# Moving the last two modulation turns into the first mLSTM head on another PSUM bank, and splitting a weight-rounding step around a PSUM evacuation

A Trainium2 kernel in raw Bass, reviewed for correctness before it was run.

## The reference

~~~python
import jax, jax.numpy as jnp
from jax import lax
import numpy as np
D_MODEL = 1024
BATCH = 1
SEQ = 512
DEPTH = 1
DEC_BATCH = 8
DEC_SEQ = 1
PAST_LEN = 2048
PAGE_SIZE = 128
ATT_HEADS = 8
ATT_HEAD_DIM = 64
ATT_WIDTH = ATT_HEADS * ATT_HEAD_DIM
MOBA_BLOCK = 256
MOBA_TOPK = 3
ATT_QUERY_CHUNK = 64
M_HEADS = 4
M_WIDTH = D_MODEL
M_V_DIM = M_WIDTH // M_HEADS
M_QK_DIM = M_V_DIM // 2
M_QK_WIDTH = M_HEADS * M_QK_DIM
M_CONV = 4
M_CHUNK = 64
NORM_EPS = 1e-6
NEG_SCORE = -1e30
COLUMN_WIDTHS = (ATT_WIDTH, ATT_WIDTH, ATT_WIDTH, ATT_WIDTH, 2 * M_QK_WIDTH, M_WIDTH, M_WIDTH, M_WIDTH,
                 2 * M_HEADS, D_MODEL, D_MODEL)
kernel_name = "moba_mlstm_gated_parallel_decoder_step"
F32 = jnp.float32
def rms_norm(x, g):
    xf = x.astype(F32)
    y = xf * lax.rsqrt(jnp.mean(xf * xf, axis=-1, keepdims=True) + NORM_EPS)
    return (y * g.astype(F32)).astype(x.dtype)
def split_columns(z):
    parts, start = [], 0
    for w in COLUMN_WIDTHS:
        parts.append(z[..., start:start + w])
        start += w
    return parts
def moba_rows(q, k_means, t, ksel):
    j = t // MOBA_BLOCK
    nb = k_means.shape[2]
    s = jnp.einsum('bhqd,bhnd->bhqn', q.astype(F32), k_means)
    past = jnp.arange(nb, dtype=jnp.int32)[None, :] < j[:, None]
    s = jnp.where(past, s, NEG_SCORE)
    _, idx = lax.top_k(s, ksel)
    own = jnp.broadcast_to(j[:, None], idx.shape[:-1] + (1,)).astype(idx.dtype)
    blocks = jnp.concatenate([idx, own], axis=-1)
    block_ok = jnp.concatenate([idx < j[:, None], jnp.ones(own.shape, bool)], axis=-1)
    pos = blocks[..., None] * MOBA_BLOCK + jnp.arange(MOBA_BLOCK, dtype=jnp.int32)
    valid = block_ok[..., None] & (pos <= t[:, None, None])
    shp = pos.shape[:3] + (-1,)
    return pos.reshape(shp), valid.reshape(shp)
def block_attend(q, k_rows, v_rows, valid):
    s = jnp.einsum('bhqd,bhqrd->bhqr', q, k_rows).astype(F32) * (ATT_HEAD_DIM ** -0.5)
    p = jax.nn.softmax(jnp.where(valid, s, NEG_SCORE), axis=-1)
    return jnp.einsum('bhqr,bhqrd->bhqd', p.astype(v_rows.dtype), v_rows)
def moba_prompt(q, k, v):
    B, S = q.shape[:2]
    qh, kh, vh = (t.transpose(0, 2, 1, 3) for t in (q, k, v))
    nb = -(-S // MOBA_BLOCK)
    pad = nb * MOBA_BLOCK - S
    k_means = jnp.pad(kh.astype(F32), ((0, 0), (0, 0), (0, pad), (0, 0)))
    k_means = k_means.reshape(B, ATT_HEADS, nb, MOBA_BLOCK, ATT_HEAD_DIM).sum(3) / MOBA_BLOCK
    ksel = min(MOBA_TOPK, max(nb - 1, 1))
    qc = ATT_QUERY_CHUNK if S % ATT_QUERY_CHUNK == 0 else S
    nqc = S // qc
    q_chunks = jnp.moveaxis(qh.reshape(B, ATT_HEADS, nqc, qc, ATT_HEAD_DIM), 2, 0)
    t_chunks = jnp.arange(S, dtype=jnp.int32).reshape(nqc, qc)
    gather = jax.vmap(jax.vmap(lambda src, idx: src[idx]))
    def body(inp):
        q_blk, t = inp
        pos, valid = moba_rows(q_blk, k_means, t, ksel)
        pos = jnp.clip(pos, 0, S - 1)
        return block_attend(q_blk, gather(kh, pos), gather(vh, pos), valid)
    out = lax.map(body, (q_chunks, t_chunks))
    out = jnp.moveaxis(out, 0, 2).reshape(B, ATT_HEADS, S, ATT_HEAD_DIM)
    return out.transpose(0, 2, 1, 3).reshape(B, S, ATT_WIDTH)
def rows_from_cache(pool, layer, new, page_table, pos):
    DB, Qn, H = new.shape[:3]
    P = page_table.shape[1] * PAGE_SIZE
    b_idx = jnp.arange(DB, dtype=jnp.int32)[:, None, None, None]
    h_idx = jnp.arange(H, dtype=jnp.int32)[None, :, None, None]
    pp = jnp.clip(pos, 0, P - 1)
    page = page_table[b_idx, pp // PAGE_SIZE]
    past = pool[layer, page, pp % PAGE_SIZE, h_idx]
    fresh = new[b_idx, jnp.clip(pos - P, 0, Qn - 1), h_idx]
    return jnp.where((pos < P)[..., None], past, fresh.astype(past.dtype))
def moba_sample(q, k, v, cache_k, cache_v, page_table, layer):
    DB, Qn = q.shape[:2]
    n_pages = page_table.shape[1]
    P = n_pages * PAGE_SIZE
    nb = -(-(P + Qn) // MOBA_BLOCK)
    ksel = min(MOBA_TOPK, max(nb - 1, 1))
    page_sums = cache_k[layer, page_table].astype(F32).sum(2)
    page_block = jnp.arange(n_pages, dtype=jnp.int32) * PAGE_SIZE // MOBA_BLOCK
    t = P + jnp.arange(Qn, dtype=jnp.int32)
    sums = (jax.ops.segment_sum(jnp.moveaxis(page_sums, 1, 0), page_block, num_segments=nb)
            + jax.ops.segment_sum(jnp.moveaxis(k.astype(F32), 1, 0), t // MOBA_BLOCK, num_segments=nb))
    k_means = jnp.transpose(sums / MOBA_BLOCK, (1, 2, 0, 3))
    qh = q.transpose(0, 2, 1, 3)
    pos, valid = moba_rows(qh, k_means, t, ksel)
    k_rows = rows_from_cache(cache_k, layer, k, page_table, pos)
    v_rows = rows_from_cache(cache_v, layer, v, page_table, pos)
    out = block_attend(qh, k_rows.astype(qh.dtype), v_rows, valid)
    return out.transpose(0, 2, 1, 3).reshape(DB, Qn, ATT_WIDTH).astype(q.dtype)
def mlstm_cell(q, k, v, i_pre, f_pre, C0, n0, m0):
    B, H, L = q.shape[:3]
    lc = M_CHUNK if L % M_CHUNK == 0 else L
    nc = L // lc
    def chunks(a):
        return jnp.moveaxis(a.reshape((B, H, nc, lc) + a.shape[3:]), 2, 0)
    causal = jnp.tril(jnp.ones((lc, lc), bool))
    logf = jax.nn.log_sigmoid(f_pre)
    def step(carry, inp):
        C, n, m = carry
        qc, kc, vc, ic, lfc = inp
        b = jnp.cumsum(lfc, axis=-1)
        d = jnp.where(causal, b[..., :, None] - b[..., None, :] + ic[..., None, :], -jnp.inf)
        inter = b + m[..., None]
        m_t = jnp.maximum(inter, d.max(-1))
        w = jnp.exp(d - m_t[..., None])
        a = jnp.exp(inter - m_t)
        s = jnp.einsum('bhtd,bhsd->bhts', qc, kc) * w
        num = a[..., None] * jnp.einsum('bhvd,bhtd->bhtv', C, qc) + jnp.einsum('bhts,bhsv->bhtv', s, vc)
        den = a * jnp.einsum('bhd,bhtd->bht', n, qc) + s.sum(-1)
        h = num / jnp.maximum(jnp.abs(den), jnp.exp(-m_t))[..., None]
        g = b[..., -1:] - b + ic
        m_new = jnp.maximum(b[..., -1] + m, g.max(-1))
        ws = jnp.exp(g - m_new[..., None])
        a_end = jnp.exp(b[..., -1] + m - m_new)
        C_new = a_end[..., None, None] * C + jnp.einsum('bhs,bhsv,bhsd->bhvd', ws, vc, kc)
        n_new = a_end[..., None] * n + jnp.einsum('bhs,bhsd->bhd', ws, kc)
        return (C_new, n_new, m_new), h
    (C, n, m), h = lax.scan(step, (C0, n0, m0),
                            (chunks(q), chunks(k), chunks(v), chunks(i_pre), chunks(logf)))
    h = jnp.moveaxis(h, 0, 2).reshape(B, H, L, M_V_DIM)
    return h, C, n, m
def mlstm_branch(qk_pre, v, o_pre, if_pre, conv_buf, C0, n0, m0, w_conv, b_conv, m_norm_g):
    B, L, ch = qk_pre.shape
    xp = jnp.concatenate([conv_buf.astype(qk_pre.dtype), qk_pre], axis=1)
    qk = lax.conv_general_dilated(xp, w_conv.astype(xp.dtype)[:, None, :], (1,), 'VALID',
                                  dimension_numbers=('NWC', 'WIO', 'NWC'), feature_group_count=ch)
    qk = jax.nn.silu(qk + b_conv.astype(qk.dtype))
    q, k = jnp.split(qk, 2, axis=-1)
    def to_heads(a, d):
        return a.reshape(B, L, M_HEADS, d).transpose(0, 2, 1, 3).astype(F32)
    qh = to_heads(q, M_QK_DIM)
    kh = to_heads(k, M_QK_DIM) * (M_QK_DIM ** -0.5)
    vh = to_heads(v, M_V_DIM)
    gates = if_pre.transpose(0, 2, 1)
    h, C, n, m = mlstm_cell(qh, kh, vh, gates[:, :M_HEADS], gates[:, M_HEADS:],
                            C0.astype(F32), n0.astype(F32), m0.astype(F32))
    h = h.transpose(0, 2, 1, 3)
    h = h * lax.rsqrt(jnp.mean(h * h, axis=-1, keepdims=True) + NORM_EPS)
    h = h * m_norm_g.astype(F32).reshape(M_HEADS, M_V_DIM)
    h = h.reshape(B, L, M_WIDTH) * jax.nn.sigmoid(o_pre.astype(F32))
    return h.astype(v.dtype), xp[:, -(M_CONV - 1):], C, n, m
def layer(x, c, attend, conv_buf, C0, n0, m0, w_ada, b_ada, norm_g, w_in, b_if, w_conv, b_conv,
          m_norm_g, w_att, w_mlstm, w_out):
    B, L, _ = x.shape
    mod = jax.nn.silu(c) @ w_ada + b_ada
    shift, scale, gate = jnp.split(mod, 3, axis=-1)
    h = rms_norm(x, norm_g) * (1 + scale[:, None]) + shift[:, None]
    aq, ak, av, az, mqk, mv, mo, mz, mif, ga, gm = split_columns(h @ w_in)
    def att_heads(a):
        return a.reshape(B, L, ATT_HEADS, ATT_HEAD_DIM)
    k_rows, v_rows = att_heads(ak), att_heads(av)
    ya = attend(att_heads(aq), k_rows, v_rows)
    ym, conv_new, C, n, m = mlstm_branch(mqk, mv, mo, mif.astype(F32) + b_if.astype(F32), conv_buf,
                                         C0, n0, m0, w_conv, b_conv, m_norm_g)
    ya = (ya * jax.nn.silu(az)) @ w_att
    ym = (ym * jax.nn.silu(mz)) @ w_mlstm
    u = jax.nn.sigmoid(ga) * ya + jax.nn.sigmoid(gm) * ym
    y = x + gate[:, None] * (u @ w_out)
    return y, k_rows, v_rows, C, n, m, conv_new
def setup_inputs(seed: int = 0) -> dict:
    key = jax.random.key(seed)
    ks = jax.random.split(key, 24)
    n_pages = PAST_LEN // PAGE_SIZE
    n_phys = (DEC_BATCH * n_pages * 5) // 4
    d_in = sum(COLUMN_WIDTHS)
    def nrm(k, shape, s=1.0):
        return s * jax.random.normal(k, shape, F32)
    page_table = jax.random.permutation(ks[0], n_phys)[:DEC_BATCH * n_pages]
    page_table = page_table.reshape(DEC_BATCH, n_pages).astype(jnp.int32)
    b_if = jnp.concatenate([nrm(ks[1], (DEPTH, M_HEADS), 0.1),
                            jnp.linspace(3.0, 6.0, M_HEADS, dtype=F32)[None] + nrm(ks[2], (DEPTH, M_HEADS), 0.1)],
                           axis=-1)
    return {
        "x_prompt": nrm(ks[3], (BATCH, SEQ, D_MODEL)),
        "x_sample": nrm(ks[4], (DEC_BATCH, DEC_SEQ, D_MODEL)),
        "cache_k": nrm(ks[5], (DEPTH, n_phys, PAGE_SIZE, ATT_HEADS, ATT_HEAD_DIM)),
        "cache_v": nrm(ks[6], (DEPTH, n_phys, PAGE_SIZE, ATT_HEADS, ATT_HEAD_DIM)),
        "state_C": nrm(ks[7], (DEPTH, DEC_BATCH, M_HEADS, M_V_DIM, M_QK_DIM)),
        "state_n": nrm(ks[8], (DEPTH, DEC_BATCH, M_HEADS, M_QK_DIM)),
        "state_m": nrm(ks[9], (DEPTH, DEC_BATCH, M_HEADS), 0.5),
        "state_conv": nrm(ks[10], (DEPTH, DEC_BATCH, M_CONV - 1, 2 * M_QK_WIDTH)),
        "page_table": page_table,
        "c_prompt": nrm(ks[11], (BATCH, D_MODEL)),
        "c_sample": nrm(ks[12], (DEC_BATCH, D_MODEL)),
        "w_ada": nrm(ks[13], (DEPTH, D_MODEL, 3 * D_MODEL), 0.5 * D_MODEL ** -0.5),
        "b_ada": nrm(ks[14], (DEPTH, 3 * D_MODEL), 0.02),
        "norm_g": 1.0 + nrm(ks[15], (DEPTH, D_MODEL), 0.05),
        "w_in": nrm(ks[16], (DEPTH, D_MODEL, d_in), D_MODEL ** -0.5),
        "b_if": b_if,
        "w_conv": nrm(ks[17], (DEPTH, M_CONV, 2 * M_QK_WIDTH), M_CONV ** -0.5),
        "b_conv": nrm(ks[18], (DEPTH, 2 * M_QK_WIDTH), 0.02),
        "m_norm_g": 1.0 + nrm(ks[19], (DEPTH, M_WIDTH), 0.05),
        "w_att": nrm(ks[20], (DEPTH, ATT_WIDTH, D_MODEL), ATT_WIDTH ** -0.5),
        "w_mlstm": nrm(ks[21], (DEPTH, M_WIDTH, D_MODEL), M_WIDTH ** -0.5),
        "w_out": nrm(ks[22], (DEPTH, D_MODEL, D_MODEL), D_MODEL ** -0.5),
        "final_g": 1.0 + nrm(ks[23], (D_MODEL,), 0.05),
    }
def reference(x_prompt, x_sample, cache_k, cache_v, state_C, state_n, state_m, state_conv, page_table,
              c_prompt, c_sample, w_ada, b_ada, norm_g, w_in, b_if, w_conv, b_conv, m_norm_g,
              w_att, w_mlstm, w_out, final_g):
    B = x_prompt.shape[0]
    xp, xs = x_prompt, x_sample
    outs_p, outs_s = [], []
    for l in range(DEPTH):
        w = (w_ada[l], b_ada[l], norm_g[l], w_in[l], b_if[l], w_conv[l], b_conv[l], m_norm_g[l],
             w_att[l], w_mlstm[l], w_out[l])
        conv0 = jnp.zeros((B, M_CONV - 1, 2 * M_QK_WIDTH), xp.dtype)
        C0 = jnp.zeros((B, M_HEADS, M_V_DIM, M_QK_DIM), F32)
        n0 = jnp.zeros((B, M_HEADS, M_QK_DIM), F32)
        m0 = jnp.zeros((B, M_HEADS), F32)
        xp, *st_p = layer(xp, c_prompt, moba_prompt, conv0, C0, n0, m0, *w)
        attend_s = lambda q, k, v, l=l: moba_sample(q, k, v, cache_k, cache_v, page_table, l)
        xs, *st_s = layer(xs, c_sample, attend_s, state_conv[l], state_C[l], state_n[l], state_m[l], *w)
        outs_p.append(st_p)
        outs_s.append(st_s)
    k_p, v_p, C_p, n_p, m_p, conv_p = [jnp.stack([o[i] for o in outs_p]) for i in range(6)]
    k_s, v_s, C_s, n_s, m_s, conv_s = [jnp.stack([o[i] for o in outs_s]) for i in range(6)]
    y_prompt = rms_norm(xp, final_g)
    y_sample = rms_norm(xs, final_g)
    return (y_prompt, y_sample, k_p, v_p, C_p, n_p, m_p, conv_p, k_s, v_s, C_s, n_s, m_s, conv_s)
_drawn_inputs = setup_inputs
def setup_inputs(seed=0):
    import zlib
    import numpy as np
    out = dict(_drawn_inputs(seed))
    spreads = {}
    factors = {'cache_k': 8.0, 'cache_v': 8.0, 'm_norm_g': 8.0}
    for name, (base, spread) in spreads.items():
        noise = np.random.default_rng([zlib.crc32(name.encode()), seed]).standard_normal(out[name].shape)
        drawn = base * np.exp(spread * noise) if base else spread * noise
        out[name] = __import__('jax').numpy.asarray(drawn.astype(out[name].dtype))
    for name, factor in factors.items():
        out[name] = (out[name] * factor).astype(out[name].dtype)
    return out
~~~

## The kernel before

This version passed the check below.

Parts that the change does not touch are left out, as marked.

~~~python
from contextlib import ExitStack
import concourse.bass as bass
from concourse import mybir
ALU = mybir.AluOpType
ACT = mybir.ActivationFunctionType
F32 = mybir.dt.float32
F32R = mybir.dt.float32r
I32 = mybir.dt.int32
AX = mybir.AxisListType.X
P = 128
D = 1024
KT = D // P
T = 512
TT = T // P
B = 8
NT = T + B
HALF = NT // 2
AH, DH = 8, 64
AW = AH * DH
PAIRS = AW // P
LAST = PAIRS - 1
MH, MQ, MV = 4, 128, 256
LOW = 32
SROWS, MROWS = LOW + B, LOW + MH
PAGE, PAGES = 128, 16
NBLK = 8
TOPK = 3
EPS = 1e-6
NEG = -1e30
SCALE = DH ** -0.5
KSCALE = MQ ** -0.5
CQ, CK, CV, CZ = 0, 512, 1024, 1536
CMQK, CMV, CMO, CMZ = 2048, 3072, 4096, 5120
CIF, CGA, CGM = 6144, 6152, 7176
T_ATT, T_ML = 0, 16
T_GATE = T_ML + 32
T_WA = T_GATE + 16
T_WM = T_WA + 8
T_OUT = T_WM + 8
T_ALL = T_OUT + 8
STEP_PAGES = 4
KV_SLOTS = 4
V_G, V_MG, V_BC, V_WC, V_BA = 0, 8, 16, 24, 56
V_ROWS = V_BA + 24
# ... lines 45 to 57 left out
def decoder_step(nc, I, O):
# ... lines 59 to 71 left out
    with ExitStack() as ctx:
        names = set()
        def sb(name, shape, dt=F32):
            return ctx.enter_context(nc.sbuf_tensor("sb_" + name, shape, dt))
        def sem(name):
            assert name not in names
            names.add(name)
            return ctx.enter_context(nc.semaphore(name))
        ps = ctx.enter_context(nc.psum_tensor("ps", [P, 8, 512], F32))
# ... lines 81 to 105 left out
        with nc.sbuf_tensor("sb_gated", [P, 6240], F32) as gated:
# ... lines 107 to 116 left out
        with nc.sbuf_tensor("sb_arenaA", [P, 10240], F32) as arenaA:
# ... lines 118 to 129 left out
        with nc.sbuf_tensor("sb_kqr", [SROWS, 1280], F32R) as kqr:
# ... lines 131 to 134 left out
        with nc.sbuf_tensor("sb_arenaB", [P, 11904], F32) as arenaB:
# ... lines 136 to 202 left out
        G = sb("G", [P, 5, 2 * MH])
# ... lines 204 to 219 left out
        MR = sb("MR", [MROWS, T])
# ... lines 221 to 308 left out
        ADA_COLS = (1024, 0, 1536, 512, None, 2048, 2560)
        W_Q = 4
        ADA_SLOT = (0, 1, 2, 0, 1, 1, 0)
        ADA_LOADS = (16, 16, 32, 32, 32, 48, 48)
        block = ctx.enter_context(nc.Block())
        @block.sync
        def _(sp):
# ... lines 316 to 435 left out
            for n, w in ((T_WA + 4, w_att), (T_WM, w_ml), (T_WM + 4, w_ml), (T_OUT, w_out), (T_OUT + 4, w_out)):
                for j in range(4):
                    tile(j, n + j, four(w)(j, 1 if n in (T_WA + 4, T_WM + 4, T_OUT + 4) else 0))
                if n == T_WM:
                    sp.wait_ge(z_done, 2 + T_WM)
                    for e in range(2):
                        sp.wait_ge(st_C[e], 16 + 16 * B // 2)
# ... lines 443 to 455 left out
        def _(pe):
            mm = nc.tensor.matmul
            tr = nc.tensor.transpose
            def ztile(j, n, xH, xL, ks=KT, part_ready=None, pages_of=None, parts=(0, 1)):
                s = j % 2
                for half in parts:
# ... lines 462 to 472 left out
                    if half == 0:
                        last.then_inc(z_half, 1)
                if pages_of is not None:
                    last = page_sums(pages_of, 2 * s + 1, HALF)
                if 1 in parts:
                    last.then_inc(z_done, 1)
            def page_sums(h, bank, col):
                pe.wait_ge(vsum_rdy, 2 * h)
# ... lines 481 to 494 left out
            def modulation(i, bank):
# ... lines 496 to 501 left out
                last.then_inc(ada_used, 1)
            def mod_turn(count, slot, bank, col):
                pe.wait_ge(ada_ev, count)
                for j in range(4):
                    last = mm(ps[:, bank, col + 9 * j:col + 9 * j + 9], modp[:, slot, j * P:(j + 1) * P], groupsum[:, :],
                              start=True, stop=True)
                last.then_inc(t_mod, 1)
            def prompt_turn(ks):
                for k in ks:
                    if k >= 4:
# ... lines 512 to 531 left out
            pe.wait_ge(v_col, 1)
            pe.wait_ge(mod_rdy, 2)
            ztile(0, T_ATT, hH, hL, part_ready=h_lo, parts=(0,))
            modulation(2, 2)
# ... lines 536 to 545 left out
            pe.wait_ge(h_dve, 5)
            pe.wait_ge(mod_rdy, 4)
            modulation(W_Q, 7)
            def gate_logits():
# ... lines 550 to 583 left out
            def attention(t, before):
# ... lines 585 to 587 left out
                else:
                    ztile(0, n, hH, hL, part_ready=h_lo, parts=(1,))
                    gate_logits()
                if before:
# ... lines 592 to 594 left out
                else:
# ... lines 596 to 601 left out
                    for j in range(TT + 1):
                        tok = slice(j * P, min((j + 1) * P, NT))
                        last = mm(ps[0:tok.stop - tok.start, 5, 8 * j:8 * j + 8], gT[:, tok], groupsum[:, 0:2 * MH],
                                  start=True, stop=True)
                    last.then_inc(g_mm, 1)
                    ztile(1, n + 1, hH, hL, parts=(1,))
                    pe.wait_ge(q_lo, 1)
                pe.wait_ge(pt_ev, 2 * t + 1)
# ... lines 610 to 613 left out
                else:
                    pe.wait_ge(g_dve, 3)
                    mm(ps[:, 7, 0:TT * MH], upper[:, :], lf[:, 0:TT, :], start=True, stop=False)
                    for j in range(1, TT):
                        last = mm(ps[:, 7, MH * j:TT * MH], ones[:, :], lf[:, 0:TT - j, :], start=False, stop=(j == TT - 1))
                    last.then_inc(g_pe, 1)
                pe.wait_ge(z_free, n + 4)
                qk(0, t)
                ztile(2, n + 2, hH, hL, parts=(0, 1) if before else (0,))
                if not before:
                    pe.wait_ge(g_dve, 4)
                    for j in range(TT):
                        last = tr(ps[0:MROWS, 7, j * P:(j + 1) * P], ec2[:, j, :], ident[:, :])
                    last.then_inc(g_pe, 1)
                    ztile(2, n + 2, hH, hL, parts=(1,))
                    pe.wait_ge(g_dve, 5)
                    for j in range(TT):
                        last = tr(ps[:, 7, MH * j:MH * j + MH], MR[0:MH, j * P:(j + 1) * P], ident[0:MH, 0:MH])
                    mm(ps[:, 7, TT * MH:2 * TT * MH], ones[0:MH, :], ends, start=True, stop=True).then_inc(g_pe, 1)
                    ztile(3, n + 3, hH, hL, parts=(0,))
                    pe.wait_ge(g_dve, 6)
                pe.wait_ge(ya_done, t + 1)
                for j in range(TT):
                    last = tr(ps[:, 7, j * P:(j + 1) * P], kT[:, j * P:(j + 1) * P], ident[:, :])
                last.then_inc(kn_mm, 1)
                ztile(3, n + 3, hH, hL, parts=(0, 1) if before else (1,))
                pe.wait_ge(kn_ev, t + 1)
                pe.wait_ge(z_free, n + 5)
# ... lines 642 to 648 left out
                qk(1, t)
            attention(0, False)
            with pe.Fori(0, PAIRS - 1) as t:
                attention(t + 1, True)
            def spread_max(h):
                pe.wait_ge(selm_rdy, h + 1)
                pe.wait_ge(c_ev, h + 1)
                pe.wait_ge(mr_lo, 1)
                mm(ps[:, 7, :], selm, MRr, start=True, stop=True).then_inc(mb_mm, 1)
            def mlstm(h, first, begun=False):
                n = T_ML + 8 * h
                if not first:
                    if not begun:
                        ztile(0, n, hH, hL)
                        ztile(1, n + 1, hH, hL)
                    spread_max(h)
                    ztile(2, n + 2, hH, hL)
                    ztile(3, n + 3, hH, hL)
                    pe.wait_ge(hn_ev, 2 * h + 1)
                pe.wait_ge(sg_rdy, 2 * h + 2)
                pe.wait_ge(ym_done, h + 1)
                for k in range(TT):
                    tok = slice(k * P, (k + 1) * P)
                    last = mm(ps[:, 4, tok], qkc[:, 1, tok], qkc[:, 0, tok], start=True, stop=True)
                last.then_inc(st_mm, 1)
                if first:
                    pe.wait_ge(mod_rdy, 5)
                for j in range(TT):
                    last = tr(ps[:, 6, j * P:(j + 1) * P], qkc[:, 1, j * P:(j + 1) * P], ident[:, :])
                last.then_inc(kt_mm, 1)
                if first:
                    pe.wait_ge(sel_dve, 4)
                    tr(ps[0:B * AH, 7, 0:P], mxA[:, :], ident[:, :]).then_inc(sel_pe, 1)
                    pe.wait_ge(sel_dve, 5)
                    mm(ps[:, 7, 128:192], ones[0:B * AH, :], dg64[:, :], start=True, stop=True).then_inc(sel_pe, 1)
                    pe.wait_ge(mx_read, 1)
                    spread_max(0)
                    ztile(2, n + 6, hH, hL)
                pe.wait_ge(w_exp, h + 1)
                pe.wait_ge(z_free, n + 6)
                for u in range(2):
                    for j in range(TT):
                        last = tr(ps[:, 7 - 2 * u, j * P:(j + 1) * P], mvT[:, u, j * P:(j + 1) * P], ident[:, :])
                    last.then_inc(vt_mm, 1)
                if first:
                    pe.wait_ge(vt_ev, 1)
                    pe.wait_ge(sel_dve, 7)
                    mm(ps[:, 7, 256:320], ones[:, :], mxA[:, :], start=True, stop=True).then_inc(sel_pe, 1)
                    ztile(3, n + 7, hH, hL)
                else:
                    ztile(0, n + 4, hH, hL)
                pe.wait_ge(vt_ev, 2 * h + 2)
                pe.wait_ge(v_one, 1)
                pe.wait_ge(mpt_rdy, h + 1)
                pe.wait_ge(kw_rdy, h + 1)
                for k in range(TT):
                    if first and k == 3:
                        pe.wait_ge(mx_read, 2)
                    last = mm(ps[:, 4 + k, 0:MV + 1], kw[:, k, :], v1[:, k, :], start=True, stop=True)
                last.then_inc(k_mm, 1)
                if first:
                    ztile(0, n + 8, hH, hL)
                else:
                    ztile(1, n + 5, hH, hL)
                pe.wait_ge(cs_rdy, h + 1)
                for q in range(TT):
                    last = mm(ps[:, 4 + q, 0:MV + 1], wt[:, q, :], v1[:, q, :], start=True, stop=(q == 0))
                    if q > 0:
                        last = mm(ps[:, 4 + q, 0:MV + 1], qd[:, (q - 1) * P:q * P], Cs[:, q - 1, :], start=False, stop=True)
                last.then_inc(pv_mm, 1)
                if first:
# ... lines 720 to 741 left out
            for e in range(2):
                last = mm(ps[:, 4, 32 * e:32 * e + 32], headsel[:, e, :], tS[:, :, :].rearrange("p a b -> p (a b)"),
                          start=True, stop=True)
            last.then_inc(sel_pe, 1)
            for a in range(2):
                for t in range(PAIRS):
                    last = tr(ps[0:B, 5 + a, t * P:(t + 1) * P], qkvS[:, 1 + a, t, :], ident[:, :])
            last.then_inc(sel_pe, 1)
            ztile(4, T_ML + 4, hH, hL)
            pe.wait_ge(ya_done, 1 + PAIRS)
            pe.wait_ge(sel_dve, 2)
            for b in range(B):
                last = mm(ps[0:B, 7, 0:P], colsel[:, b, 0:B], score[:, b * P:(b + 1) * P], start=(b == 0), stop=(b == B - 1))
            last.then_inc(sel_pe, 1)
            pe.wait_ge(sel_act, 1)
            modulation(5, 6)
            ztile(5, T_ML + 5, hH, hL)
            pe.wait_ge(ada_ev, 5)
            modulation(6, 6)
            pe.wait_ge(sel_dve, 3)
            mm(ps[:, 7, :], ones[0:B, :], pend.rearrange("p b n -> p (b n)"), start=True, stop=True).then_inc(sel_pe, 1)
            pe.wait_ge(ada_ev, 6)
            mod_turn(5, 1, 6, 0)
            mod_turn(6, 0, 6, 36)
            mlstm(0, True)
            mlstm(1, False, True)
            with pe.Fori(0, MH - 2) as h:
                mlstm(h + 2, False)
            ztile(0, T_GATE, hH, hL)
            ztile(1, T_GATE + 1, hH, hL)
            pe.wait_ge(c_ev, 1 + MH)
            pe.wait_ge(ym_done, 1 + MH)
            pe.wait_ge(sam_dve, 1)
            mm(ps[:, 7, 0:64], ones[0:B, :], dgS[:, :, :].rearrange("p b n -> p (b n)"), start=True, stop=True)\
                .then_inc(sam_pe, 1)
            for k in range(KT):
                last = tr(ps[0:11, 4 + k // 4, (k % 4) * P:(k % 4 + 1) * P], preS[:, k, :], ident[:, :])
            last.then_inc(sam_pe, 1)
            ztile(2, T_GATE + 2, hH, hL)
            pe.wait_ge(sam_act, 2)
            for k in range(KT):
                last = tr(ps[0:SROWS, 4 + k // 4, (k % 4) * P:(k % 4 + 1) * P], cvS2[:, (k + 4) % KT, :], ident[:, :])
            last.then_inc(sam_pe, 1)
            def last_values(s):
                pe.wait_ge(ld_page[s % 4], 64 * (8 + 2 * (MH - 1) + s // 4 + 1))
# ... lines 787 to 793 left out
            last.then_inc(sam_pe, 1)
            ztile(3, T_GATE + 3, hH, hL, parts=(0,))
            pe.wait_ge(abc_rdy, 1)
            page_sums(MH, 7, P).then_inc(ys_mm, 1)
            ztile(3, T_GATE + 3, hH, hL, parts=(1,))
            pe.wait_ge(ys_ev, 1)
            own = ident[:, :].rearrange("p (c b) -> p c b", b=32)[:, :, 0:B]
# ... lines 801 to 833 left out
            pe.wait_ge(ym_lo, 3)
            pe.wait_ge(mod_rdy, 5)
            pe.wait_ge(kq_used, 2 + 8)
            for j in range(4):
# ... lines 838 to 858 left out
            def out_tokens(i):
                pe.wait_ge(z_free, T_OUT + (5 if i < 2 else 6))
                for k in range(KT):
                    for u, w in ((uH, hH), (uH, hL), (uL, hH)):
                        last = mm(ps[:, i, :], u[:, k, i * P:(i + 1) * P], w[:, k, 0:D // 2],
                                  start=(k == 0 and u is uH and w is hH), stop=(k == KT - 1 and u is uL))
                last.then_inc(ot_mm, 1)
            pe.wait_ge(kq_lo, 1 + 4)
            out_tokens(0)
            out_turn(1, 3)
            pe.wait_ge(y_acc, 2 + 3)
            for k in range(KT):
                g = k % 4
                last = mm(ps[32 * g:32 * g + 32, 4, :], uS[:, k, :], wraw[:, :, k, :], start=(k < 4), stop=(k >= 4))
            last.then_inc(fin_pe, 1)
            out_tokens(1)
            pe.wait_ge(fin_act, 4)
            mm(ps[0:B, 5, :], groupsum[:, 0:B], groups, start=True, stop=True).then_inc(ot_mm, 1)
            out_tokens(2)
            out_tokens(3)
        @block.scalar
        def _(act):
            chain = Chain(act, act_chain)
            f = nc.scalar.activation
            def high(j, n, quad, ks=KT, after_short=False):
                act.wait_ge(ld_w[j % 4], 16 * (quad + 1))
                for half, used in ((0, z_done if after_short else z_half), (1, z_done)):
                    part = slice(half * ks // 2, (half + 1) * ks // 2)
                    act.wait_ge(used, n + 1)
                    f(wH[:, j % 2, part], wraw[:, j % 4, part], ACT.Copy).then_inc(hi_done, 1)
            def leave(j, n, dst, func, last=None):
                act.wait_ge(z_done, n + 3)
                ins = f(halves(dst), zps(j % 2), func)
                if last is not None:
                    ins = f(last, ps[:, 2 * (j % 2) + 1, HALF - last.shape[-1]:HALF], func)
                ins.then_inc(z_free, 1)
            def last_tap(e, h):
                k = bass.ds(h + (V_WC + 3 * KT + MH * e), 1)
                f(chunk(cvS, h + MH * e), ps[:, 2 * e + 1, HALF - B:HALF], ACT.Copy, scale=vcol[:, k])
            def chunk(buf, i):
                return buf[:, bass.ds(i, 1), :].rearrange("p o n -> p (o n)")
            act.sem_inc(z_free, 2)
            act.sem_inc(pt_ev, 1)
            act.sem_inc(pt4_ev, 1)
            act.sem_inc(hn_ev, 1)
            act.sem_inc(c_ev, 1)
            act.sem_inc(st_k, 16)
            act.sem_inc(st_v, 16)
# ... lines 907 to 916 left out
            def ada_leave(i, bank, turned_):
                act.wait_ge(ada_used, i + 1)
                if turned_:
                    act.wait_ge(t_mod, turned_)
                return f(modp[:, i % 2, :], ps[:, bank, :], ACT.Copy)
            act.wait_ge(ld_x, 32)
# ... lines 923 to 931 left out
            last.then_inc(x_nrm, 1)
            ada_leave(0, 0, 0).then_inc(ada_ev, 1)
            def turned_out(k):
                act.wait_ge(t_x, k + 2 if k < 4 else k + 4)
                f(xT[:, k, :], ps[:, 4 + k % 4, :], ACT.Copy).then_inc(xT_act, 1)
            def prompt_high(half):
                part = slice(4 * half, 4 * half + 4)
                for k in range(4 * half, 4 * half + 4):
                    if k % 2 == 0:
                        act.wait_ge(h_dve, 3 * half + (1 if k % 4 == 0 else 3))
                    else:
                        act.wait_ge(mod_rdy, 2 * half + 2)
                        act.wait_ge(xT_dve, 3 * half + 2)
                        chain(f(xT[:, k, :], xT[:, k, :], ACT.Identity, scale=hscale[:, k, B:B + 1], bias=modT[:, k, B:B + 1]))
# ... lines 946 to 950 left out
            turned_out(2)
            ada_leave(1, 1, 0).then_inc(ada_ev, 1)
            high(0, 0, 0)
            high(1, 1, 0)
            prompt_high(0)
            ada_leave(2, 2, 1).then_inc(ada_ev, 1)
            turned_out(4)
            turned_out(6)
            ada_leave(3, 5, 2).then_inc(ada_ev, 1)
            act.wait_ge(t_x, KT + 4)
            f(stT[:, :, :].rearrange("p k n -> p (k n)"), ps[:, 6, 0:192], ACT.Copy).then_inc(st_ev, 1)
# ... lines 962 to 1012 left out
            def samples_kept(i, n, t):
                act.wait_ge(z_done, n + 3)
                f(qkvS[:, i, bass.ds(t, 1), :].rearrange("p o n -> p (o n)"), ps[:, 2 * (i % 2) + 1, HALF - B:HALF], ACT.Copy)
            def attention(t, before):
# ... lines 1017 to 1033 left out
                copy_out(0, t, before)
                high(3, n + 3, quad)
                weights(0, t)
                samples_kept(2, n + 2, t)
# ... lines 1038 to 1043 left out
                normalise(0, t)
                high(0, n + 4, quad + 1)
                if not before:
                    gate_exps()
# ... lines 1048 to 1054 left out
                leave(1, n + 3, yaT[:, bass.ds(t, 1), :].rearrange("p o n -> p (o n)"), ACT.Silu)
                high(1, n + 5, quad + 1)
                weights(1, t)
            attention(0, False)
            with act.Fori(0, PAIRS - 1) as t:
                attention(t + 1, True)
            normalise(1, PAIRS - 1)
            high(2, T_ML + 2, T_ML // 4)
            act.wait_ge(z_done, T_ML + 3)
            last_tap(0, 0)
            leave(0, T_ML, pre[:, 0, 3:3 + NT], ACT.Copy, chunk(preS, 0))
            turned(1, PAIRS - 1)
            high(3, T_ML + 3, T_ML // 4)
            act.wait_ge(z_done, T_ML + 1 + 3)
            last_tap(1, 0)
            leave(1, T_ML + 1, pre[:, 1, 3:3 + NT], ACT.Copy, chunk(preS, MH))
# ... lines 1071 to 1087 left out
            for e in range(2):
                act.wait_ge(cv_rdy, e + 1)
                f(qkc[:, e, :], ps[:, 4 + e, :], ACT.Silu).then_inc(sg_rdy, 1)
                if e == 0:
                    ada_leave(5, 6, 4).then_inc(ada_ev, 1)
            high(2, T_ML + 6, T_ML // 4 + 1)
            leave(0, T_ML + 4, go[:, 0, :], ACT.Sigmoid, chunk(goS, 0))
            ada_leave(6, 6, 4).then_inc(ada_ev, 1)
            high(3, T_ML + 7, T_ML // 4 + 1)
            leave(1, T_ML + 5, go[:, 1, :], ACT.Sigmoid, chunk(goS, 1))
# ... lines 1098 to 1115 left out
                    choice_weights()
            def mlstm(h, first, begun=False):
                n, quad = T_ML + 8 * h, T_ML // 4 + 2 * h
                if first:
                    decays(h, True)
                else:
                    if not begun:
                        high(2, n + 2, quad)
                    act.wait_ge(z_done, n + 3)
                    last_tap(0, h)
                    leave(0, n, pre[:, 0, 3:3 + NT], ACT.Copy, chunk(preS, h))
                    high(3, n + 3, quad)
                    act.wait_ge(z_done, n + 1 + 3)
                    last_tap(1, h)
                    leave(1, n + 1, pre[:, 1, 3:3 + NT], ACT.Copy, chunk(preS, h + MH))
                    decays(h, False)
                    for e in range(2):
                        act.wait_ge(cv_rdy, 2 * h + e + 1)
                        f(qkc[:, e, :], ps[:, 4 + e, :], ACT.Silu).then_inc(sg_rdy, 1)
                    high(0, n + 4, quad + 1)
                    leave(0, n + 2, mvT[:, 0, :], ACT.Copy, chunk(vS, 2 * h))
                    high(1, n + 5, quad + 1)
                    leave(1, n + 3, mvT[:, 1, :], ACT.Copy, chunk(vS, 2 * h + 1))
                for u in range(2):
                    act.wait_ge(vt_mm, 2 * h + u + 1)
                    f(v1[:, :, u * P:(u + 1) * P], ps[:, 7 - 2 * u, :].rearrange("p (j n) -> p j n", j=TT), ACT.Copy)\
                        .then_inc(vt_ev, 1)
                if first:
                    high(0, n + 8, quad + 2)
                    leave(0, n + 6, gz[:, 0, :], ACT.Silu, chunk(gzS, 2 * h))
                    high(1, n + 9, quad + 2)
                    leave(1, n + 7, gz[:, 1, :], ACT.Silu, chunk(gzS, 2 * h + 1))
                    high(2, n + 10, quad + 2)
                else:
                    for u in range(2):
                        high(2 + u, n + 6 + u, quad + 1)
                        leave(u, n + 4 + u, go[:, u, :], ACT.Sigmoid, chunk(goS, 2 * h + u))
                act.wait_ge(pv_mm, h + 1)
                for q in range(TT):
                    last = f(sqh[:, q, :], ps[:, 4 + q, 0:MV], ACT.Square, accum_out=ssm[:, q:q + 1])
                last.then_inc(hn_ev, 1)
                act.wait_ge(rs1_rdy, h + 1)
                f(dl[:, 1, :], dl[:, 3, :], ACT.Sqrt).then_inc(rs2_rdy, 1)
                act.wait_ge(norm_rdy, h + 1)
                for q in range(TT):
                    last = f(hn[:, q, 0:MV], ps[:, 4 + q, 0:MV], ACT.Copy, scale=dl[:, 2, q:q + 1])
                last.then_inc(hn_ev, 1)
                if not first:
                    high(0, n + 8, quad + 2)
                    leave(0, n + 6, gz[:, 0, :], ACT.Silu, chunk(gzS, 2 * h))
                    high(1, n + 9, quad + 2)
                    act.wait_ge(z_done, n + 10)
                    f(halves(gz[:, 1, :]), zps(1), ACT.Silu)
                    f(chunk(gzS, 2 * h + 1), ps[:, 3, HALF - B:HALF], ACT.Silu)
# ... lines 1170 to 1178 left out
            mlstm(0, True)
            mlstm(1, False, True)
            with act.Fori(0, MH - 2) as h:
                mlstm(h + 2, False)
            act.dma_start(O["conv_s"][0, :, 0:2, :], I["state_conv"][0, :, 1:3, :]).then_inc(st_misc, 16)
            def gate_leave(j, t):
# ... lines 1185 to 1222 left out
            with act.Fori(0, 3) as i:
                n, quad = T_GATE + 4 * i + 4, T_GATE // 4 + i + 1
                for j in range(4):
                    high((j + 2) % 4, n + j + 2, quad + (j + 2) // 4)
                    gate_leave(j, i + 1)
                    if j % 2 == 1:
                        states_out(j // 2, i)
            for j in range(8):
                if j == 2:
                    act.wait_ge(z_done, 2 + T_WA)
                    f(hH[:, :, 0:T], ymT[:, :, 0:T], ACT.Copy).then_inc(ym_hi, 1)
                if j in (1, 3):
# ... lines 1235 to 1245 left out
            with act.Fori(0, 2) as t:
                n, quad = T_WM + 4 * t, T_WM // 4 + t
                for j in range(4):
                    high((j + 2) % 4, n + j + 2, quad + (j + 2) // 4)
# ... lines 1250 to 1254 left out
            def wide_high(j):
                act.wait_ge(ld_w[j % 4], 16 * (T_OUT // 4 + 2))
                act.wait_ge(z_done, T_OUT + 2)
                f(hH[:, :, (j - 4) * P:(j - 3) * P], wraw[:, j % 4], ACT.Copy).then_inc(ym_hi, 1)
            def out_leave(j):
                if j >= 2:
                    act.wait_ge(ot_mm, j - 1)
                else:
                    act.wait_ge(u_lo, 2 + KT)
                act.wait_ge(z_done, T_OUT + j + 3)
                f(halves(oT[:, j % 2, :]), zps(j % 2), ACT.Copy, scale=modT[:, 16 + j, B:B + 1])
                f(oS[:, j % 2, :], ps[:, 2 * (j % 2) + 1, HALF - B:HALF], ACT.Copy).then_inc(ot_act, 1)
# ... lines 1267 to 1320 left out
        def _(pool):
            chain = Chain(pool, pool_chain)
            tt = nc.gpsimd.tensor_tensor
            def fill(ap, value, pattern, mult, op, other, base=0):
                chain(nc.gpsimd.memset(ap, value))
                return nc.gpsimd.affine_select(out=ap, in_=ap, compare_op=op, fill=other, base=base, pattern=pattern,
                                               channel_multiplier=mult)
            def low(j, n, ks=KT):
                for half in range(2):
                    part = slice(half * ks // 2, (half + 1) * ks // 2)
# ... lines 1331 to 1485 left out
        def _(dve):
# ... lines 1487 to 1517 left out
            dve.wait_ge(v_col, 1)
            def bias_added(part, bank, col):
                n = part.stop - part.start
                return tt(modT[:, part, :], ps[:, bank, col:col + 9 * n].rearrange("p (k n) -> p k n", n=9),
# ... lines 1522 to 1529 left out
            def prompt_half(half, bank):
                part = slice(4 * half, 4 * half + 4)
                dve.wait_ge(t_mod, 2 * half + 2)
                bias_added(part, bank, 36)
                chain(bias_added(slice(8 + 4 * half, 12 + 4 * half), bank, 0))
                v.scalar_tensor_tensor(hscale[:, part, :], modT[:, 8 + 4 * half:12 + 4 * half, :], 1.0,
                                       over(vcol[:, V_G + 4 * half:V_G + 4 * half + 4], 9), ALU.add, ALU.mult).then_inc(mod_rdy, 2)
                dve.wait_ge(mod_rdy, 2 * half + 2)
                dve.wait_ge(xT_dve, 3)
                prompt_part(4 * half)
# ... lines 1540 to 1656 left out
            for e in range(2):
                v.tensor_copy(selc[:, e, :], rowsel[:, e, :]).then_inc(selc_rdy, 1)
            attention(0, False)
            with dve.Fori(0, PAIRS - 1) as t:
                chain.loop(t, 2 * 1 + 2 * 1 + 5 * 1)
# ... lines 1662 to 1694 left out
            convolve(0, 0)
            convolve(1, 0)
            dve.wait_ge(sel_pe, 3)
            chain(v.tensor_reduce(bsum[:, :, :], ps[0:B, 7, 0:P].rearrange("p (n w h) -> p h n w", n=NBLK, w=2),
                                  AX, ALU.add))
            sm = bsum[:, :, :].unsqueeze(2).broadcast_to([B, AH, NBLK, NBLK])
            sn = bsum[:, :, :].unsqueeze(3).broadcast_to([B, AH, NBLK, NBLK])
            tt(cmpA, sm, sn, ALU.is_gt)
            chain(tt(cmpB, sm, sn, ALU.is_equal))
            chain(tt(cmpB, cmpB, earlier[:, :, :].unsqueeze(1).broadcast_to([B, AH, NBLK, NBLK]), ALU.mult))
            chain(tt(cmpA, cmpA, cmpB, ALU.add))
            chain(v.tensor_reduce(pen[:, :].rearrange("p (h n) -> p h n", n=NBLK), cmpA, AX, ALU.add))
            chain(v.tensor_scalar(pen[:, :], pen[:, :], float(TOPK), NEG, ALU.is_ge, ALU.mult))
            tt(pend, pen[:, :].unsqueeze(1).broadcast_to([B, B, AH * NBLK]), over(ident[0:B, 0:B], AH * NBLK),
               ALU.mult).then_inc(sel_dve, 1)
            dve.wait_ge(sel_pe, 4)
            sc = score.rearrange("p (b n w h) -> p b n w h", b=B, n=NBLK, w=2)
            for w in range(2):
                last = tt(sc[:, :, :, w, :], sc[:, :, :, w, :],
                          ps[:, 7, :].rearrange("p (b h n) -> p b n h", b=B, h=AH), ALU.add)
            chain(last)
            dve.wait_ge(t_mod, 6)
            bias_added(slice(16, 24), 6, 0).then_inc(mod_rdy, 1)
            by_bh = score.rearrange("p (b g h) -> p b h g", b=B, g=PAGES)
            mx3 = mxA[:, :].rearrange("p (b h) -> p b h", b=B)
            v.tensor_reduce(mx3, by_bh, AX, ALU.max).then_inc(sel_dve, 1)
            dve.wait_ge(sel_pe, 5)
            chain(v.tensor_reduce(mx64[:, :], ps[0:B * AH, 7, 0:P], AX, ALU.max))
            v.tensor_scalar(dg64[:, :], ident[0:B * AH, 0:B * AH], mx64[:, 0:1], None, ALU.mult).then_inc(sel_dve, 1)
            dve.wait_ge(sel_pe, 6)
            chain(tt(mx3, ps[:, 7, 128:192].rearrange("p (b h) -> p b h", b=B), selfp[:, :, :], ALU.max))
            dve.sem_inc(mx_read, 1)
            tt(by_bh, by_bh, over(mx3, PAGES), ALU.subtract)
            tt(selfp[:, :, :], selfp[:, :, :], mx3, ALU.subtract).then_inc(sel_dve, 1)
            def choice_sums():
                dve.wait_ge(sel_act, 2)
                v.tensor_reduce(mx3, by_bh, AX, ALU.add).then_inc(sel_dve, 1)
            def choice_total():
                dve.wait_ge(sel_pe, 7)
                chain(tt(mx3, ps[:, 7, 256:320].rearrange("p (b h) -> p b h", b=B), selfp[:, :, :], ALU.add))
                dve.sem_inc(mx_read, 1)
            def choice_normalise():
                chain(v.reciprocal(mx3, mx3))
                tt(selfp[:, :, :], selfp[:, :, :], mx3, ALU.mult).then_inc(sel_dve, 1)
                dve.wait_ge(sel_dve, 8)
            def value_pair(s, h, first):
# ... lines 1741 to 1745 left out
                if not first:
                    dve.wait_ge(z_done, T_ML + 8 * h + 10)
                dve.wait_ge(pair_free[0], 2 * h + e + 1)
                v.tensor_reduce(vacc[e], vpairs[1], AX, ALU.add).then_inc(pair_free[1], 1)
# ... lines 1750 to 1767 left out
                dve.wait_ge(g_act, 3)
                awf = aw[:, :, :].rearrange("p a h -> p (a h)")
                tt(dgS[:, :, :], awf.unsqueeze(1).broadcast_to([B, B, 2 * MH]), over(ident[0:B, 0:B], 2 * MH), ALU.mult)\
                    .then_inc(sam_dve, 1)
                v.memset(cvS2, 0.0)
                chain(tt(cvS[:, :, :], cvS[:, :, :], cvP[:, :, :], ALU.add))
                dve.sem_inc(sam_dve, 1)
            def mlstm(h, first):
                n = T_ML + 8 * h
                if not first:
                    convolve(0, h)
                    convolve(1, h)
                if h > 1:
                    value_pair(4, h - 1, False)
                if first:
                    choice_sums()
                dve.wait_ge(st_mm, h + 1)
                dve.wait_ge(w_rdy, h + 1)
                v.scalar_tensor_tensor(wt[:, :, :], wt[:, :, :], KSCALE, ps[:, 4, :].rearrange("p (j n) -> p j n", j=TT),
                                       ALU.mult, ALU.mult)
                tt(qd, qd, qkc[:, 0, P:T], ALU.mult).then_inc(mpt_rdy, 1)
                dve.wait_ge(kt_mm, h + 1)
                dve.wait_ge(g_act, 3)
                v.scalar_tensor_tensor(kw, ps[:, 6, :].rearrange("p (j n) -> p j n", j=TT), KSCALE,
                                       wa[:, 0:TT, h:h + 1].broadcast_to([P, TT, P]), ALU.mult, ALU.mult).then_inc(kw_rdy, 1)
                if first:
                    choice_total()
                if h == 1:
                    value_pair(4, 0, True)
                dve.wait_ge(k_mm, h + 1)
                chain(v.tensor_copy(Cs[:, 0, :], ps[:, 4, 0:MV + 1]))
                for k in range(1, TT):
                    last = v.scalar_tensor_tensor(Cs[:, k, :], Cs[:, k - 1, :], wa[:, TT + k - 1, h:h + 1],
                                                  ps[:, 4 + k, 0:MV + 1], ALU.mult, ALU.add)
                    if k < TT - 1:
                        chain(last)
                last.then_inc(cs_rdy, 1)
                if h == 1:
                    choice_normalise()
                if first:
                    value_pair(0, h, first)
                else:
                    value_pair(6, h - 1, h == 1)
# ... lines 1811 to 1854 left out
            dve.wait_ge(sam_act, 4)
            low_rows = slice(LOW, SROWS)
            tt(kqr[low_rows, 0:2 * AW], kqN[low_rows, :], kqr[low_rows, 0:2 * AW].bitcast(F32), ALU.subtract)\
                .then_inc(kq_lo, 1)
# ... lines 1859 to 1861 left out
            for e in range(2):
                r = slice(DH * e, DH * e + DH)
                tt(yaS[r], yaS[r], inv_t[r, e], ALU.mult)
                last = tt(tS[r], qkvS[r, 2], sp_t[r, e], ALU.mult)
# ... lines 1866 to 1890 left out
            def attention_leaves(c):
                dve.wait_ge(z_done, T_WA + c + 3)
                tt(halved(sga, c), zps(c % 2), halved(sga, c), ALU.mult).then_inc(z_free, 1)
            with dve.Fori(0, 3) as t:
# ... lines 1895 to 1927 left out
            with dve.Fori(0, 2) as t:
                for j in range(4):
                    c = 4 * t + j
                    dve.wait_ge(z_done, c + (T_WM + 3))
                    tt(halved(sgm, c), zps(j % 2), halved(sgm, c), ALU.mult).then_inc(z_free, 1)
                    dve.wait_ge(z_free, c + (T_WM + 3))
# ... lines 1934 to 1948 left out
            def added(x, acc, alpha, count):
                dve.wait_ge(ot_mm, count)
                chain(tt(acc, acc, alpha, ALU.mult))
                tt(x[:, second], x[:, second], acc, ALU.add).then_inc(y_acc, 1)
            def finish(i, number, std, whole=False):
                rows = B if whole else P
                x, y = (xs2, ysN) if whole else (xN[:, i], yN[:, i])
# ... lines 1956 to 1995 left out
_INS = ["x_prompt", "x_sample", "cache_k", "cache_v", "state_C", "state_n", "state_m", "state_conv",
        "page_table", "c_prompt", "c_sample", "w_ada", "b_ada", "norm_g", "w_in", "b_if", "w_conv",
        "b_conv", "m_norm_g", "w_att", "w_mlstm", "w_out", "final_g"]
_OUTS = [("y_p", (1, T, D)), ("y_s", (B, 1, D)),
# ... lines 2000 to 2005 left out
def kernel(**inputs):
# ... lines 2007 to 2011 left out
    for name in _INS:
        a = np.ascontiguousarray(inputs[name])
        arrays["in_" + name] = a
        ins[name] = nc.dram_tensor("in_" + name, a.shape, mybir.dt.from_np(a.dtype), kind="ExternalInput").ap()
    for name, shape in _OUTS:
        outs[name] = nc.dram_tensor("out_" + name, shape, F32, kind="ExternalOutput").ap()
# ... lines 2018 to 2021 left out
~~~

## The change

The change takes the last two modulation turns (column chunks 5 and 6) off the TensorE path that leads into the first mLSTM head. They now run after `ztile(2, n + 6)` and write PSUM bank 5 instead of bank 6, and VectorE adds the bias after its `wt` and `qd` products. TensorE therefore waits for `mod_rdy` only before the second value transpose. In the other heads ScalarE evacuates the second value tile between the two halves of the next `high`, so that `z_free` comes earlier.

~~~diff
--- before.py
+++ after.py
@@ -670,10 +670,8 @@
                 for k in range(TT):
                     tok = slice(k * P, (k + 1) * P)
                     last = mm(ps[:, 4, tok], qkc[:, 1, tok], qkc[:, 0, tok], start=True, stop=True)
                 last.then_inc(st_mm, 1)
-                if first:
-                    pe.wait_ge(mod_rdy, 5)
                 for j in range(TT):
                     last = tr(ps[:, 6, j * P:(j + 1) * P], qkc[:, 1, j * P:(j + 1) * P], ident[:, :])
                 last.then_inc(kt_mm, 1)
                 if first:
@@ -683,11 +681,15 @@
                     mm(ps[:, 7, 128:192], ones[0:B * AH, :], dg64[:, :], start=True, stop=True).then_inc(sel_pe, 1)
                     pe.wait_ge(mx_read, 1)
                     spread_max(0)
                     ztile(2, n + 6, hH, hL)
+                    mod_turn(5, 1, 5, 0)
+                    mod_turn(6, 0, 5, 36)
                 pe.wait_ge(w_exp, h + 1)
                 pe.wait_ge(z_free, n + 6)
                 for u in range(2):
+                    if first and u == 1:
+                        pe.wait_ge(mod_rdy, 5)
                     for j in range(TT):
                         last = tr(ps[:, 7 - 2 * u, j * P:(j + 1) * P], mvT[:, u, j * P:(j + 1) * P], ident[:, :])
                     last.then_inc(vt_mm, 1)
                 if first:
@@ -759,11 +761,8 @@
             pe.wait_ge(ada_ev, 5)
             modulation(6, 6)
             pe.wait_ge(sel_dve, 3)
             mm(ps[:, 7, :], ones[0:B, :], pend.rearrange("p b n -> p (b n)"), start=True, stop=True).then_inc(sel_pe, 1)
-            pe.wait_ge(ada_ev, 6)
-            mod_turn(5, 1, 6, 0)
-            mod_turn(6, 0, 6, 36)
             mlstm(0, True)
             mlstm(1, False, True)
             with pe.Fori(0, MH - 2) as h:
                 mlstm(h + 2, False)
@@ -879,11 +878,11 @@
         @block.scalar
         def _(act):
             chain = Chain(act, act_chain)
             f = nc.scalar.activation
-            def high(j, n, quad, ks=KT, after_short=False):
+            def high(j, n, quad, ks=KT, after_short=False, parts=(0, 1)):
                 act.wait_ge(ld_w[j % 4], 16 * (quad + 1))
-                for half, used in ((0, z_done if after_short else z_half), (1, z_done)):
+                for half, used in tuple(((0, z_done if after_short else z_half), (1, z_done))[i] for i in parts):
                     part = slice(half * ks // 2, (half + 1) * ks // 2)
                     act.wait_ge(used, n + 1)
                     f(wH[:, j % 2, part], wraw[:, j % 4, part], ACT.Copy).then_inc(hi_done, 1)
             def leave(j, n, dst, func, last=None):
@@ -1133,10 +1132,11 @@
                         act.wait_ge(cv_rdy, 2 * h + e + 1)
                         f(qkc[:, e, :], ps[:, 4 + e, :], ACT.Silu).then_inc(sg_rdy, 1)
                     high(0, n + 4, quad + 1)
                     leave(0, n + 2, mvT[:, 0, :], ACT.Copy, chunk(vS, 2 * h))
-                    high(1, n + 5, quad + 1)
+                    high(1, n + 5, quad + 1, parts=(0,))
                     leave(1, n + 3, mvT[:, 1, :], ACT.Copy, chunk(vS, 2 * h + 1))
+                    high(1, n + 5, quad + 1, parts=(1,))
                 for u in range(2):
                     act.wait_ge(vt_mm, 2 * h + u + 1)
                     f(v1[:, :, u * P:(u + 1) * P], ps[:, 7 - 2 * u, :].rearrange("p (j n) -> p j n", j=TT), ACT.Copy)\
                         .then_inc(vt_ev, 1)
@@ -1712,10 +1712,8 @@
             for w in range(2):
                 last = tt(sc[:, :, :, w, :], sc[:, :, :, w, :],
                           ps[:, 7, :].rearrange("p (b h n) -> p b n h", b=B, h=AH), ALU.add)
             chain(last)
-            dve.wait_ge(t_mod, 6)
-            bias_added(slice(16, 24), 6, 0).then_inc(mod_rdy, 1)
             by_bh = score.rearrange("p (b g h) -> p b h g", b=B, g=PAGES)
             mx3 = mxA[:, :].rearrange("p (b h) -> p b h", b=B)
             v.tensor_reduce(mx3, by_bh, AX, ALU.max).then_inc(sel_dve, 1)
             dve.wait_ge(sel_pe, 5)
@@ -1785,8 +1783,11 @@
                 dve.wait_ge(w_rdy, h + 1)
                 v.scalar_tensor_tensor(wt[:, :, :], wt[:, :, :], KSCALE, ps[:, 4, :].rearrange("p (j n) -> p j n", j=TT),
                                        ALU.mult, ALU.mult)
                 tt(qd, qd, qkc[:, 0, P:T], ALU.mult).then_inc(mpt_rdy, 1)
+                if first:
+                    dve.wait_ge(t_mod, 6)
+                    bias_added(slice(16, 24), 5, 0).then_inc(mod_rdy, 1)
                 dve.wait_ge(kt_mm, h + 1)
                 dve.wait_ge(g_act, 3)
                 v.scalar_tensor_tensor(kw, ps[:, 6, :].rearrange("p (j n) -> p j n", j=TT), KSCALE,
                                        wa[:, 0:TT, h:h + 1].broadcast_to([P, TT, P]), ALU.mult, ALU.mult).then_inc(kw_rdy, 1)
~~~

## The check

The check is the build for the chip, then a run in the instruction-level simulator with its race detector on. The run must end, and the outputs must be finite and agree with the reference within bounds. The ways it can end:

A. it passes
B. a data race: two accesses to the same memory (SBUF, PSUM or DRAM) that nothing orders, a PSUM bank conflict among them
C. a semaphore race: a wait that different increments can meet, or an increment or clear that is not ordered with a wait and can change what the wait sees
D. deadlock or hang: instructions wait on each other for ever, whether the build finds the cycle, the simulator stops, or the run times out
E. NaN or inf turns up in an output or on the way
F. wrong values: finite, but they differ from the reference by more than the check allows
G. a read of memory that was never written or still holds another tile's data, or an access out of bounds
H. the build refuses the kernel: no space, an operand or instruction that the hardware rules do not allow, or a check of the builder such as low-precision accumulation
I. the chip stops the program with an error

## The review, before the run

**Bank 6 (least trusted).** `modulation(6, 6)` fills bank 6. ScalarE empties it with `ada_leave(6, 6, 4).then_inc(ada_ev, 1)`, which reads all of `ps[:, 6, :]` into `modp[:, 0, :]`. The next writer is the key transpose in `mlstm(0, True)`: `tr(ps[:, 6, j * P:(j + 1) * P], qkc[:, 1, ...])`.

The old code ordered these two accesses more than once. `pe.wait_ge(ada_ev, 6)` stood before the turns, and `pe.wait_ge(mod_rdy, 5)` stood before the transposes. Both waits are gone.

TensorE now waits for only three things between `modulation(6, 6)` and the transposes:
- `sel_dve` 3 is VectorE's `pend` product. It depends on `sel_pe` 3, which was signalled before `modulation(5, 6)`.
- `sg_rdy` 2 is incremented by the second Silu. In ScalarE's order that Silu precedes `high(2, T_ML + 6, ...)`, `leave(0, T_ML + 4, ...)` and then `ada_leave(6, 6, 4)`, so it says nothing about the later read.
- `ym_done` 1 looks like an initial credit, because the final wait is `1 + MH`. Its increment is not shown.

The earlier `pe.wait_ge(ada_ev, 5)` covers only chunk 5. The wait for `ada_ev` 6 is now inside `mod_turn(6, 0, 5, 36)`, after the transposes have been issued.

Nothing therefore orders ScalarE's read of bank 6 before TensorE's write to it. After `ada_ev` reaches 5, ScalarE still owes one 512-column Silu, two 512-column copies and the sigmoid evacuation. TensorE owes `modulation(6, 6)`, one 512-column matmul and four score matmuls. The two can overlap, and even a lucky schedule carries no ordering edge. The PSUM page of the Trainium skill calls simultaneous access by two engines to one bank and quadrant a collision. If the write came first, `modp` would also hold transposed keys instead of gate modulation.

**Bank 5, new use.** Its previous reader is the Silu with `e == 1`, covered by `sg_rdy` 2. The turns write columns 0–35 and 36–71, and `bias_added(slice(16, 24), 5, 0)` reads 8·9 = 72 columns after `t_mod` 6. The next writer is the `u == 1` transpose, behind `pe.wait_ge(mod_rdy, 5)`. Safe.

**Counts.** `ada_ev` reaches 4 from chunks 0–3, then 5 and 6; slot 4 is `W_Q` and has no such leave. `t_mod` goes from 4 to 6. `mod_rdy` gets 2 + 2 + 1 = 5. The counts match, and `modp` slots 1 and 0 are not refilled afterwards.

**Deadlock.** VectorE now stops at `t_mod` 6 after it has signalled `mpt_rdy`. TensorE reaches the turns after `sel_dve` 5, `mx_read` 1, `spread_max(0)` and tile `T_ML + 6`. VectorE supplies its part of these before it stops. `w_rdy` presumably follows from `spread_max(0)`, which also precedes the turns. `kw_rdy` and `sel_pe` 7 are needed only later. No cycle was found.

**Split `high`.** For `n + 5`, part 0 waits for `z_half` at `n + 6` and part 1 for `z_done` at `n + 6`. The `leave(1, n + 3, ...)` in between also waits for `z_done` at `n + 6`. Two `hi_done` increments still occur in the same order, and the repeated `ld_w` wait is harmless. This holds in the static head and in every loop trip.

**Bank 7.** The order of the `sel_pe`, `mx_read` and `mb_mm` uses is unchanged.

**Shapes and numerics.** The matmul forms, dtypes and arithmetic are unchanged; only the PSUM bank differs. No new uninitialised read appears apart from the bank 6 hazard.

A: 8%, B: 84%, C: 1%, D: 3%, E: 0.5%, F: 2%, G: 0.5%, H: 0.5%, I: 0.5%.

Forecast: B.

## The result

The version failed with a data race.

~~~text
PsumBankConflict: PSUM bank conflict (core 0): Activation READ(ps) and the earlier PE WRITE(ps) both use PSUM bank 6, partitions 0-31, and nothing orders them: the earlier instruction is PE instruction #1431 and engine Activation is only synchronized with PE instructions through #1422. Two engines may not access one 2048-byte PSUM bank within the same 32-partition quadrant at the same time, reads included and whether or not their bytes overlap (here partitions 0-127 on PE and 0-127 on Activation): the bank is one single-ported RAM per partition and the hardware does not arbitrate. On trn2 the NEFF runs to completion and NRT reports TRAINIUM_NC_ERROR_TYPE_PSUM_COLLISION (NRT_EXEC_COMPLETED_WITH_ERR, code 1004), a colliding read can return corrupted data and a colliding Activation or DVE write is mostly dropped; measured for every pairing of a PE write, an Activation read or write and a DVE read or write in one block, clean across quadrants and across banks. Order the two with a semaphore wait, or put them on different banks. (neuron-cc's scheduler fences such pairs, in a pass concourse does not run; Tile serializes the accesses to each PSUM bank.)
Prior Instruction I-4295 :  PE Matmult out=[dt.float32@ps_set+3456:[[4096, 128], [1, 128]]] in=[dt.float32@sb_ident_set:[[128, 128], [1, 128]], dt.float32@sb_arenaB_set+2968:[[11904, 128], [1, 128]]] start_tensor_calc=True stop_tensor_calc=True is_transpose=True tile_size=(128, 128) tile_position=(0, 0)  update:S[kt_mm]++1
Current Instruction I-7289 : ACT Activation wait:S[t_mod]>=4 out=[dt.float32@sb_gated_set:[[6240, 128], [1, 512]]] in=[dt.float32@ps_set+3072:[[4096, 128], [1, 512]], 0, 1, 0] func=ActivationFunctionType.Copy  update:S[ada_ev]++1
~~~

## The repair

A later version passed the same check. Against the failing version:

~~~diff
--- before.py
+++ after.py
@@ -665,18 +665,20 @@
                     ztile(2, n + 2, hH, hL)
                     ztile(3, n + 3, hH, hL)
                     pe.wait_ge(hn_ev, 2 * h + 1)
                 pe.wait_ge(sg_rdy, 2 * h + 2)
                 pe.wait_ge(ym_done, h + 1)
                 for k in range(TT):
                     tok = slice(k * P, (k + 1) * P)
                     last = mm(ps[:, 4, tok], qkc[:, 1, tok], qkc[:, 0, tok], start=True, stop=True)
                 last.then_inc(st_mm, 1)
+                if first:
+                    pe.wait_ge(ada_ev, 6)
                 for j in range(TT):
                     last = tr(ps[:, 6, j * P:(j + 1) * P], qkc[:, 1, j * P:(j + 1) * P], ident[:, :])
                 last.then_inc(kt_mm, 1)
                 if first:
                     pe.wait_ge(sel_dve, 4)
                     tr(ps[0:B * AH, 7, 0:P], mxA[:, :], ident[:, :]).then_inc(sel_pe, 1)
                     pe.wait_ge(sel_dve, 5)
                     mm(ps[:, 7, 128:192], ones[0:B * AH, :], dg64[:, :], start=True, stop=True).then_inc(sel_pe, 1)
                     pe.wait_ge(mx_read, 1)
~~~

## Why

**The fault.** `modulation(6, 6)` leaves a 512-column product in PSUM bank 6. ScalarE copies it out later with `ada_leave(6, 6, 4).then_inc(ada_ev, 1)`. The next writer of bank 6 on TensorE is the key transpose in `mlstm(0, True)`: `tr(ps[:, 6, j * P:(j + 1) * P], qkc[:, 1, ...], ident[:, :])`.

The passing version ordered the copy before the transposes by these two waits, and also by the one inside `mod_turn(6, 0, 6, 36)`:
- `pe.wait_ge(ada_ev, 6)` stood before `mod_turn(5, 1, 6, 0)`, ahead of `mlstm(0, True)`.
- `pe.wait_ge(mod_rdy, 5)` stood directly before the transposes. It waited for VectorE's `bias_added(slice(16, 24), 6, 0)`, which followed `t_mod` 6, which followed `ada_ev` 6.

The change moved the turns to bank 5. That removed VectorE's modulation read of bank 6, but not ScalarE's. The explicit `ada_ev` 6 wait was deleted, and the one inside `mod_turn(6, 0, 5, 36)` now comes after the transposes. The `mod_rdy` 5 wait moved to the second value transpose, which also comes later.

The waits that remain before the transposes do not cover the copy. `sg_rdy` 2 is raised by the Silu with `e == 1`. ScalarE issues that Silu before `high(2, T_ML + 6, ...)`, `leave(0, T_ML + 4, ...)` and `ada_leave(6, 6, 4)`.

**The tool message.**
- The ScalarE instruction reads `ps_set+3072`, which is 6 · 512, over 512 columns. It waits for `t_mod` >= 4 and increments `ada_ev`. Its output starts at offset 0 of `sb_gated`. Slot 1 of `modp` lies 512 columns above slot 0, so offset 0 can only be slot 0, which is chunk 6 (6 % 2 = 0) and not chunk 5.
- The TensorE instruction writes `ps_set+3456`, which is 3072 + 384. That is the transpose with `j` = 3, the one that increments `kt_mm`.
- ScalarE is synchronized with TensorE through #1422, and the conflict is #1431. After the last matmul of `modulation(6, 6)`, which increments `ada_used`, come one `pend` matmul, four score matmuls and four transposes, nine in all. The numbers fit if waits are not counted. ScalarE then knows that its data was produced, while TensorE knows nothing of the copy's end.

The message calls the TensorE write "earlier". The detector thus recorded the write of transposed keys before the copy that should have fetched the modulation.

**The repair.** Its only added lines are:

`if first:`
`    pe.wait_ge(ada_ev, 6)`

They stand before the transposes. `ada_ev` reaches 6 only through the increment attached to the copy of chunk 6, so the bank is read before TensorE writes it again. This cures the fault. It adds the missing release edge, and it protects the data as well as the bank.

The wait adds no cycle. From TensorE, the copy and the ScalarE work just before it need `ada_used`, `t_mod` 4 and earlier `z_half` and `z_done` counts, all of which TensorE gives before this point, and the run passed. The `ada_ev` waits inside the two later `mod_turn` calls become redundant.

**Unrelated lines.** These all stay unchanged in the passing version:
- the move to bank 5;
- the wait for `mod_rdy` 5 before the `u == 1` transpose;
- the moved `bias_added`;
- the `parts` argument of `high` and its split use.

The evidence does not settle what values the failing version would have returned, since the check stopped at the conflict.

## On a chip

It can fail there too, depending on timing. The PSUM page of the Trainium skill says that two engines on one bank and quadrant at once raise a collision, end the run with status 1004 and mostly give the reader wrong data. By the code, even without exact overlap, transposes that land first would put key data into `modp` in place of the columns from 2560 on, which are gate modulation; no chip run is shown.

## The review in hindsight

The review named the right bank, both instructions and the right letter. The deciding step was to pair ScalarE's remaining read of bank 6 with TensorE's next write to it, and then to test the remaining TensorE waits against ScalarE's own order: `sg_rdy` 2 "says nothing about the later read". It also saw that the surviving wait for `ada_ev` 6 inside `mod_turn(6, 0, 5, 36)` comes after the transposes.

One comparison can be tightened. After `ada_ev` 5 ScalarE does owe the second Silu, as the review counted, but TensorE waits for `sg_rdy` 2, so that Silu has finished before the score matmuls and the transposes. From there ScalarE owes the two copies of `high` and the sigmoid evacuation before the racing read. The conclusion does not change.

The checks it marked safe, namely bank 5, the semaphore counts, the split `high` and the absence of a cycle, are consistent with the later version that kept those lines and passed.

## What to carry to other kernels

When work moves off a PSUM bank, list every access that the old waits ordered, not only the one that moved: a wait placed for a consumer's data may also be the only signal that the bank is free. For the next writer of the old bank, look for a wait or barrier that shows the last access by each other engine complete, such as a wait on an increment attached to that access. An increment from an earlier instruction of that engine does not cover a later read. Between two engines, PSUM must be ordered per bank and quadrant, reads included.
